# A change to a kernel

A Trainium2 kernel in raw Bass. Each change is traced through the code before it is run; then its result is given, and at the end why.

## The inputs

From the reference program:

~~~python
D_MODEL = 1024
BATCH = 1
SEQ = 256
DEPTH = 1
MEM_LEN = 256
DIFF_HEADS = 4
DIFF_HEAD_DIM = 64
DIFF_WIDTH = DIFF_HEADS * 2 * DIFF_HEAD_DIM
MOBA_HEADS = 8
MOBA_HEAD_DIM = 64
MOBA_WIDTH = MOBA_HEADS * MOBA_HEAD_DIM
MIX_WIDTH = DIFF_WIDTH + MOBA_WIDTH
MOBA_BLOCK = 256
MOBA_TOPK = 3
Q_BLOCK = 128
ROPE_THETA = 500000.0
ROT_DIM = 64 // 4
MEM_HEADS = 4
MEM_HEAD_DIM = D_MODEL // MEM_HEADS
N_EXPERTS = 32
TOP_K = 4
D_FF = D_MODEL
SWIGLU_ALPHA = 1.702
SWIGLU_LIMIT = 7.0
LN_EPS = 1e-5
RMS_EPS = 1e-5
DEEPNORM_ALPHA = (2.0 * DEPTH) ** 0.25
DEEPNORM_BETA = (8.0 * DEPTH) ** -0.25
kernel_name = "hybrid_diffattn_moba_memxattn_moe_deepnorm"
~~~

The reference program's inputs, by name, type and shape:

~~~text
x: float32 [1, 256, 1024]
mem: float32 [1, 256, 1024]
w_in: float32 [1, 1024, 3072]
diff_lambda_q1: float32 [1, 64]
diff_lambda_k1: float32 [1, 64]
diff_lambda_q2: float32 [1, 64]
diff_lambda_k2: float32 [1, 64]
diff_subln_g: float32 [1, 128]
w_mix_out: float32 [1, 1024, 1024]
ln1_g: float32 [1, 1024]
ln1_b: float32 [1, 1024]
mem_ln_g: float32 [1024]
mem_ln_b: float32 [1024]
w_mem_q: float32 [1, 1024, 1024]
w_mem_kv: float32 [1, 1024, 2048]
w_mem_o: float32 [1, 1024, 1024]
ln2_g: float32 [1, 1024]
ln2_b: float32 [1, 1024]
w_router: float32 [1, 1024, 32]
b_router: float32 [1, 32]
w_mlp1: float32 [1, 32, 1024, 2048]
b_mlp1: float32 [1, 32, 2048]
w_mlp2: float32 [1, 32, 1024, 1024]
b_mlp2: float32 [1, 32, 1024]
ln3_g: float32 [1, 1024]
ln3_b: float32 [1, 1024]
~~~

## The kernel

This version passes the check below. Parts that the changes do not touch are left out, as marked.

~~~python
from contextlib import ExitStack
import math
import numpy as np
import concourse.bass as bass
from concourse import mybir
F32 = mybir.dt.float32
F32R = mybir.dt.float32r
BF16 = mybir.dt.bfloat16
I32 = mybir.dt.int32
ALU = mybir.AluOpType
ACT = mybir.ActivationFunctionType
AX = mybir.AxisListType
ds = bass.ds
P = 128
D = 1024
S = 256
NT = S // P
KC = D // P
HD = 64
MAPS = 16
GROUP = 4
SEG = 3 * P
SCALE = HD ** -0.5
MEM_HEADS = 4
MEM_SCALE = (D // MEM_HEADS) ** -0.5
ROT = 8
E = 32
TOPK = 4
SLOTS = 64
# ... lines 30 to 33 left out
ALPHA = 2.0 ** 0.25
LAMBDA_INIT = 0.2
# ... lines 36 to 42 stand in the diff
BY_TILE = [(t, q) for t in range(NT) for q in range(2)]
BY_HALF = [(t, q) for q in range(2) for t in range(NT)]
C_ID, C_IOTA, C_HOT, C_MASK, C_COS, C_SIN, C_TRI = 0, 128, 192, 225, 609, 625, 641
C_KEPT, C_TRIG_END, C_END = 225, 641, 769
BLOCKS = [("in", b) for b in range(6)] + [("kv", 2), ("kv", 3), ("out", 0), ("out", 1), ("kv", 0), ("kv", 1),
# ... lines 48 to 65 left out
    plan, used, by_age = {}, [0] * 8, list(range(8))
# ... lines 67 to 79 left out
    take([("S", m) for m in range(6)] + tiles("mq"))
    take([("S", 6), ("S", 7)], without(tiles("mq")))
# ... lines 82 to 84 left out
    take([("S", m) for m in range(8, 14)] + tiles("vm", 1))
# ... lines 86 to 108 left out
def decoder_layer(nc, a):
    plan, bank_jobs = plan_banks()
    w_dram = {"in": a["w_in"][0], "kv": a["w_mem_kv"][0], "out": a["w_mix_out"][0],
              "q": a["w_mem_q"][0], "o": a["w_mem_o"][0]}
    with ExitStack() as ctx:
        def sb(name, shape, dt=F32):
            return ctx.enter_context(nc.sbuf_tensor(name, shape, dt))
        def sem(name):
            return ctx.enter_context(nc.semaphore(name))
        banks = [ctx.enter_context(nc.psum_tensor(f"bank{i}", [P, 512], F32)) for i in range(8)]
        live = sb("live", [P, 6144])
# ... lines 120 to 125 left out
        rT = live[:, 0:2048].rearrange("p (c n) -> p c n", c=KC)
# ... lines 127 to 130 left out
        lg = live[:, 2560:2560 + NT * E].rearrange("p (t e) -> p t e", t=NT)
        best = live[:, 2624:2624 + NT * 8].rearrange("p (t e) -> p t e", t=NT)
        route = live[:, 2640:2640 + 4 * NT * E].rearrange("p (a t e) -> p a t e", a=4, t=NT)
        mask_b = live[:, 2896:2896 + NT * E // 2].bitcast(BF16).rearrange("p (t e) -> p t e", t=NT)
        h2 = live[:, 4096:6144].rearrange("p (t n) -> p t n", t=NT)
        h_parts = live[:, 0:3072].bitcast(BF16).rearrange("p (t j n) -> p t j n", t=NT, j=3)
        x_e = live[:, 3072:3584].rearrange("p (c n) -> p c n", c=KC)
# ... lines 138 to 144 stand in the diff
        bias_parts, b2 = bias_home[0:96, :], bias_home[96:P, :].bitcast(F32)
        pick = sb("pick", [P, NT, SLOTS], BF16)
        ident_b = sb("ident_b", [P, P], BF16)
        hot = sb("hot", [96, SLOTS], BF16)
        turned_weights = sb("turned_weights", [P, S])
        const = sb("const", [P, C_KEPT])
        pos = sb("pos", [P, NT, E + 1])
        wt = sb("wt", [P, NT, E])
        stats = sb("stats", [P, 2, 2, 6])
        mv_ln = sb("mv_ln", [P, 8, 2])
        ln_s = sb("ln_s", [P, 8, 2])
        small = sb("small", [P, 16])
        half = small[:, 14:15]
# ... lines 158 to 162 left out
        mem_s = turned_weights[:, 128:160].rearrange("p (a h t) -> p a h t", a=4, h=MEM_HEADS)
        ident = const[:, C_ID:C_ID + P]
# ... lines 165 to 170 stand in the diff
        qT = at_place("qT", [P, 4, S], F32, 4)
        kT = at_place("kT", [P, 4, S], F32, 4, 4096)
# ... lines 173 to 183 left out
        gb = at_place("gb", [P, 2, D], F32, 21)
        h = at_place("h", [P, NT, D], F32, 22)
        last_gb = at_place("last_gb", [P, 2, D], F32, 2)
        last_hidT = at_place("last_hidT", [P, 512], F32, 4)
# ... lines 188 to 214 left out
        drained = [sem(f"bank_drained{i}") for i in range(8)]
        x_in, h_in = [sem(f"x_in{i}") for i in range(UNITS)], sem("h_in")
# ... lines 217 to 219 left out
        gb_in, last_gb_in = sem("gb_in"), sem("last_gb_in")
        small_in, bias_in, router_in, b2_in = sem("small_in"), sem("bias_in"), sem("router_in"), sem("b2_in")
        unit_in = [sem(f"unit_in{i}") for i in range(RAW)]
        high_ready, low_ready = sem("high_ready"), sem("low_ready")
        unit_used = sem("unit_used")
# ... lines 225 to 232 stand in the diff
        var_ready, rstd_ready, ln_ready = sem("var_ready"), sem("rstd_ready"), sem("ln_ready")
# ... lines 234 to 239 left out
        part_ready = [sem(f"part_ready{t}") for t in range(NT)]
        rest_ready = [sem(f"rest_ready{t}") for t in range(NT)]
        sweeps_ready = sem("sweeps_ready")
        first_half_in, piece_in = [sem(f"first_half_in{i}") for i in range(HALVES)], [sem(f"piece_in{i}") for i in range(HALVES)]
        up_used, down_used = sem("up_used"), sem("down_used")
        before_last_half_in, last_half_in = ([sem(f"{name}{u}") for u in range(2)] for name in ("before_last_half_in", "last_half_in"))
        hot_ready, hot_used = sem("hot_ready"), sem("hot_used")
        pick_ready, pick_w_ready = sem("pick_ready"), sem("pick_w_ready")
        gathered, x_e_ready = sem("gathered"), sem("x_e_ready")
        up_done, up_read = sem("up_done"), sem("up_read")
# ... lines 250 to 257 left out
        def bank_for(pe, *name):
            b, n = plan[name]
            if n:
                pe.wait_ge(drained[b], n)
            return banks[b]
# ... lines 263 to 266 left out
        def wait_filled(eng, *name):
            b, n = plan[name]
            eng.wait_ge(filled[b], n + 1)
            return banks[b]
# ... lines 271 to 276 left out
        def wait_unit_used(eng, u):
            blk, q = u // UNITS, u % UNITS
            if q < UNITS - 1:
                eng.wait_ge(unit_used, (UNITS - 1) * blk + q + 1)
            else:
                wait_filled(eng, *last_job[blk])
        def expert_src(e, k):
            if k < UPS:
                rows = a["w_mlp1"][0, ds(e, 1), 4 * P * k:4 * P * (k + 1), :]
                return rows.rearrange("a (p c) n -> p (a c n)", c=4)
            return a["w_mlp2"][0, ds(e, 1), :, :].rearrange("a (p c) n -> p (a c n)", c=8)
        def slot(at):
# ... lines 289 to 294 stand in the diff
            def load_unit(u):
                tensor, cb = BLOCKS[u // UNITS]
                q = u % UNITS
# ... lines 298 to 301 left out
            def load_gains(gain, bias):
                sp.dma_start(gb[:, 0, :], row(gain)).then_inc(gb_in, 16)
                sp.dma_start(gb[:, 1, :], row(bias)).then_inc(gb_in, 16)
            for q in range(UNITS):
# ... lines 306 to 308 left out
                else:
                    for c, landed in enumerate((first_in, unit_in[0])):
                        sp.dma_start(w_raw[:, 0, c, :], w_dram["in"][P * c:P * (c + 1), 0:512]).then_inc(landed, 16)
# ... lines 312 to 318 left out
            def load_small():
# ... lines 320 to 323 left out
                sp.dma_start(router_in_rows[:, :, :], a["w_router"]).then_inc(router_in, 16)
# ... lines 325 to 331 stand in the diff
                    wait_filled(sp, "S", 15)
                    wait_drained(sp, "S", 15)
                    sp.wait_ge(folded_ready, 1)
                    sp.wait_ge(roped, 4)
                    sp.wait_ge(o_ready, 1)
                    sp.wait_ge(squared, 8)
                elif place == 6:
# ... lines 339 to 361 stand in the diff
                part = slice(8192 * half // 2, 8192 * (half + 1) // 2)
                sp.dma_start(slot(at)[:, part], expert_src(e, k)[:, part]).then_inc((piece_in if half else first_half_in)[at], 16)
            def load_up(e, before, parity):
                for k in range(UPS):
                    if k:
                        sp.wait_ge(up_done, before + 1)
                    else:
                        sp.wait_ge(up_used, before * 3 + 2)
                    load(e, k, 3 * parity + k)
            def load_up_halves(e, before, parity):
                for n in range(2 * UPS):
                    if n < 3:
                        sp.wait_ge(up_used, before * 3 + n + 1)
                    else:
                        sp.wait_ge(up_done, before + 1)
                    load_half(e, n // 2, 3 * parity + n // 2, n % 2)
            def load_down(e, before, parity):
                sp.wait_ge(down_done, before + 1)
                load(e, UPS, 3 * parity + UPS)
            def load_down_halves(e, before, parity):
                sp.wait_ge(down_used, before + 1)
# ... lines 383 to 392 stand in the diff
                if u == RAW + 1:
# ... lines 394 to 399 left out
                if u == 33:
                    sp.wait_ge(ln_ready, 4)
# ... lines 402 to 405 left out
                        sp.dma_start(bias_f[E * i:E * (i + 1), :], a["b_mlp1"][0]).then_inc(bias_in, 16)
# ... lines 407 to 417 stand in the diff
                    load_up(sp.snap(2 * i + parity + 4), sp.snap(2 * i + parity + 2), parity)
                    load_down(sp.snap(2 * i + parity + 3), sp.snap(2 * i + parity + 1), 1 - parity)
            sp.wait_ge(sweeps_ready, 1)
            sweeps = sp.value_load(sweeps_i[0:1, 0:1], min_val=1, max_val=S // SLOTS)
            more = sp.value_load(sweeps_i[0:1, 1:2], min_val=0, max_val=S // SLOTS - 1)
# ... lines 423 to 467 left out
            def step(ins):
                steps[0] += 1
                ins.then_inc(pool_step, 1)
                pool.wait_ge(pool_step, steps[0])
# ... lines 472 to 484 left out
        def _(pe):
# ... lines 486 to 706 left out
            project_rows(14, left_o, (("mo", 0, 0), ("mo", 0, 1)), mem_outputs)
# ... lines 708 to 719 stand in the diff
                for c in chunks:
                    if c % 4 == 0:
                        wait_drained(pe, "rT", t, c // 4)
                    mm = pe.matmul(b[:, 0:E], rT[:, c, P * t:P * (t + 1)], router_g[:, c, :],
                                   start=(c == 0), stop=(c == KC - 1))
# ... lines 725 to 755 stand in the diff
            pe.matmul(b[:, 0:E], tri_b[:, :], mask_b[:, 1, :], start=False, stop=True)
# ... lines 757 to 765 stand in the diff
                pe.wait_ge(drained[i], bank_jobs[i])
            def gather():
                for c in range(KC):
                    for n in range(6):
                        t, part = n // 3, n % 3
                        at = 4 * P * (c // 4) + c % 4
                        mm = pe.matmul(xg[:, SLOTS * c:SLOTS * (c + 1)], h_parts[:, t, part, at:at + 4 * P - 3:4],
                                       pick[:, t, :], start=(n == 0), stop=(n == 5))
                mm.then_inc(gathered, 1)
            def scatter(first=False, last=False):
                weights, rows_out = (last_back, last_y) if last else (back, y_e)
# ... lines 777 to 794 left out
            def add_down_bias(t):
                pe.wait_ge(wtT_ready, 1)
                pe.wait_ge(b2_in, 16)
                for g in range(2):
                    mm = pe.matmul(acc[t][g][:, :], wtT[:, P * t:P * (t + 1)], b2[:, 512 * g:512 * (g + 1)],
                                   start=False, stop=False)
                return mm
            def turn_picks(n):
                pe.wait_ge(pick_w_ready, n)
                for t in range(NT):
                    mm = pe.transpose(xg[:, P * t:P * (t + 1)], pick_w[:, t, :], ident)
                mm.then_inc(turned, 1)
            def turn_hidden(n, to):
                pe.wait_ge(hid_ready, n)
                for q in range(4):
                    mm = pe.transpose(to[:, P * q:P * (q + 1)], glu[:, q:512:4], ident)
# ... lines 811 to 817 stand in the diff
                    for g in range(2):
                        mm = pe.matmul(up[j][64 * g:64 * g + SLOTS, :], hot[:, :], columns(bias_parts, j, g),
                                       start=True, stop=False)
                        if first and j == 0 and g == 0:
                            mm.then_inc(turned, 1)
                mm.then_inc(hot_used, 1)
                def scatter_two_ago():
                    pe.wait_ge(y_ready, earlier[0])
                    pe.wait_ge(back_ready, earlier[1])
# ... lines 827 to 842 stand in the diff
                            mm = pe.matmul(up[j][64 * g:64 * g + SLOTS, :], x_e[:, k, :], columns(row, j, g),
# ... lines 844 to 849 stand in the diff
                        turn_weights()
                    if k == 3 and weights:
                        pe.wait_ge(wtT_ready, 1)
                    if k == 3 and earlier is not None:
                        turn_hidden(earlier[1], ty)
                        turn_picks(earlier[1])
                    if tokens and k % 2 and k < KC - 1:
                        add_tokens(k // 2)
                    if bias and k in (3, 5):
                        add_down_bias(k // 4)
            def gather_next(n):
# ... lines 861 to 874 stand in the diff
                        for g in range(2):
                            col = D * (4 * u + c) + 512 * g
                            mm = pe.matmul(to[64 * g:64 * g + SLOTS, :],
                                           stationary[:, P * c + 64 * u:P * c + 64 * u + SLOTS],
                                           slot(at)[:, col:col + 512],
                                           start=(u == 0 and c == 0), stop=(u == 1 and c == 3))
                    mm.then_inc(down_done if u else down_used, 1)
# ... lines 882 to 931 stand in the diff
        @block.scalar
        def _(act):
            def bias_part(i):
# ... lines 935 to 939 left out
                act.activation(bias_parts[rows, :], bias_f[rows, :], ACT.Copy)\
                    .then_inc(bias_cast if i < 2 else bias_split, 1)
            def copy_rows(name, dst, tiles):
                for t, q in tiles:
                    b = wait_filled(act, name, t, q)
                    act.activation(dst[:, 4 * q:4 * q + 4, P * t:P * (t + 1)],
                                   b[:, :].rearrange("p (c n) -> p c n", c=4), ACT.Copy).then_inc(drained_by(name, t, q), 1)
            units = [0]
            def split(count):
                for _ in range(count):
                    u = units[0]
                    units[0] += 1
                    act.wait_ge(unit_in[u % RAW], 16 * (u // RAW + 1))
                    if u >= SPLIT:
                        wait_unit_used(act, u - SPLIT)
                    act.activation(w_high[:, (u + 2) % SPLIT], w_raw[:, u % RAW], ACT.Copy).then_inc(high_ready, 1)
# ... lines 956 to 1091 left out
            copy_mem_probs(2)
            split_pair(1)
# ... lines 1094 to 1128 stand in the diff
            h_part(2, 0)
            h_part(2, 1)
            def sigmoids(n):
                act.wait_ge(glu_ready, n)
                act.activation(sig, glu, ACT.Sigmoid, scale=SW_ALPHA).then_inc(sig_ready, 1)
            def copy_hidden(n, src, dst):
                act.wait_ge(hid_turned, n)
                act.activation(dst, src, ACT.Copy).then_inc(hidT_ready, 1)
            def copy_result(n, src, dst):
                act.wait_ge(down_done, n)
                act.activation(dst, src, ACT.Copy).then_inc(y_ready, 1)
            sigmoids(1)
            act.wait_ge(gathered, 2)
# ... lines 1142 to 1180 left out
        def _(dve):
            steps = [0]
            def step(ins):
                steps[0] += 1
                ins.then_inc(dve_step, 1)
                dve.wait_ge(dve_step, steps[0])
            def copy_rows(name, dst, tiles):
                for t, q in tiles:
                    b = wait_filled(dve, name, t, q)
                    dve.tensor_copy(dst[:, 4 * q:4 * q + 4, P * t:P * (t + 1)],
                                    b[:, :].rearrange("p (c n) -> p c n", c=4)).then_inc(drained_by(name, t, q), 1)
            units, turns = [0], [0]
            def split(count):
                for _ in range(count):
                    u = units[0]
                    units[0] += 1
                    dve.wait_ge(high_ready, u + 1)
                    dve.tensor_tensor(w_low[:, u % RAW], w_raw[:, u % RAW], w_high[:, (u + 2) % SPLIT].bitcast(F32),
                                      ALU.subtract).then_inc(low_ready, 1)
# ... lines 1200 to 1203 left out
            def split_rows(name, dst, tiles):
                for t, q in tiles:
                    b = wait_filled(dve, name, t, q)
                    at = (slice(4 * q, 4 * q + 4), slice(P * t, P * (t + 1)))
# ... lines 1208 to 1211 left out
            def variance(n):
                step(dve.bn_aggr(mv_ln[:, n, :], stats[:, n % 2, :, :].rearrange("p a b -> p (a b)")))
                dve.tensor_scalar(ln_s[:, n, 0:1], mv_ln[:, n, 1:2], EPS / ALPHA ** 2 if n >= 6 else EPS, None, ALU.add).then_inc(var_ready, 1)
            def apply_norm(n, x, src, gb=gb):
                halves = [slice(0, 512), slice(512, D)]
                for q in range(2):
                    step(dve.scalar_tensor_tensor(out=x[:, halves[q]], in0=src[q], scalar=mv_ln[:, n, 0:1],
                                                  in1=gb[:, 0, halves[q]], op0=ALU.subtract, op1=ALU.mult))
                    if q == 0:
# ... lines 1221 to 1236 stand in the diff
                                         op0=ALU.mult, op1=ALU.add).then_inc(drained_by("lg", t), 1)
                wait_drained(dve, "lg", t)
                dve.wait_ge(rstd_ready, 4 + t + 1)
                step(dve.scalar_tensor_tensor(out=lg[:, t, :], in0=lg[:, t, :], scalar=ln_s[:, 4 + t, 1:2],
                                              in1=folded[:, 1, :], op0=ALU.mult, op1=ALU.add))
                step(dve.max(best[:, t, :], lg[:, t, :]))
                step(dve.memset(best[:, t, TOPK:8], 3e38))
                step(dve.match_replace(route[:, 0, t, :], best[:, t, :], lg[:, t, :], -BIG))
                dve.tensor_tensor(mask_b[:, t, :], route[:, 0, t, :], lg[:, t, :], ALU.not_equal).then_inc(mask_ready, 1)
            def place(t):
                b = wait_filled(dve, "rank", t)
                dve.wait_ge(mask_ready, t + 1)
                ins = dve.scalar_tensor_tensor(out=pos[:, t, 0:E], in0=b[:, 0:E], scalar=1.0, in1=mask_b[:, t, :],
                                               op0=ALU.add, op1=ALU.mult)
                if t == 0:
                    ins.then_inc(drained_by("rank", 0), 1)
                    wait_drained(dve, "rank", 0)
# ... lines 1254 to 1260 stand in the diff
                dve.scalar_tensor_tensor(out=x, in0=x, scalar=ALPHA, in1=b[:, :], op0=ALU.mult, op1=ALU.add)\
                    .then_inc(drained_by(name, cb, t), 1)
# ... lines 1263 to 1295 left out
                    dve.tensor_tensor(scores[:, g % 2, i, :], b[:, 0:SEG], mask, ALU.add).then_inc(drained_by("S", m), 1)
# ... lines 1297 to 1310 left out
            def mix_group(g):
# ... lines 1312 to 1319 left out
                for i, t, at in parts:
                    p0 = scores[:, g % 2, i, at]
                    last = dve.scalar_tensor_tensor(out=p0, in0=p0, scalar=recips[:, g, t, i:i + 1],
# ... lines 1323 to 1399 left out
            for t in range(NT):
                for j in range(4):
                    o = mem_o[:, t, P * j:P * (j + 1)]
                    last = dve.scalar_tensor_tensor(out=o, in0=o, scalar=rms[:, 2, 4 * t + j:4 * t + j + 1], in1=sub_g[:, :],
# ... lines 1404 to 1463 left out
            def copy_picks(to):
                dve.tensor_copy(to[:, :, :], banks[3][:, 0:S].rearrange("p (t n) -> p t n", t=NT)).then_inc(back_ready, 1)
            def mark(e):
                dve.tensor_copy(hot[:, :], const[0:96, ds(C_HOT + e, 1)].broadcast_to([96, SLOTS])).then_inc(hot_ready, 1)
            dve.wait_ge(bias_split, 1)
            mark(0)
# ... lines 1470 to 1503 stand in the diff
                step(dve.tensor_scalar(small[:, 8 + i:9 + i], small[:, 8:9], float(SLOTS * i), small[:, 7 + i:8 + i],
                                       ALU.is_gt, ALU.add))
            dve.tensor_copy(sweeps_i[:, 0:1], small[:, 11:12])
            step(dve.tensor_scalar(small[:, 13:14], small[:, 11:12], -1.0, None, ALU.add))
            dve.tensor_copy(sweeps_i[:, 1:2], small[:, 13:14]).then_inc(sweeps_ready, 1)
            dve.wait_ge(route_exp, 1)
            step(dve.tensor_tensor(route[:, 2], route[:, 2], route[:, 1], ALU.mult))
            step(dve.tensor_reduce(small[:, 2:4], route[:, 2], AX.X, ALU.add))
            step(dve.reciprocal(small[:, 4:6], small[:, 2:4]))
            for t in range(NT):
# ... lines 1514 to 1528 stand in the diff
                    nxt = dve.snap(now + 1)
                    dve.wait_ge(gathered, now)
# ... lines 1531 to 1536 left out
                    dve.wait_ge(up_done, now)
# ... lines 1538 to 1576 left out
def kernel(**inputs):
# ... lines 1578 to 1580 left out
    arrays, args = {}, {}
    for name in _INS:
# ... lines 1583 to 1586 left out
        args[name] = nc.dram_tensor(f"in_{name}", x.shape, mybir.dt.from_np(x.dtype), kind="ExternalInput").ap()
    for name in ("ln2_g", "ln2_b"):
        cols = np.ascontiguousarray(np.asarray(inputs[name])[0].reshape(KC, P).T)
        arrays[f"in_{name}_cols"] = cols
        args[name + "_cols"] = nc.dram_tensor(f"in_{name}_cols", cols.shape, F32, kind="ExternalInput").ap()
# ... lines 1592 to 1597 stand in the diff
    args["out"] = nc.dram_tensor("out", (1, S, D), F32, kind="ExternalOutput").ap()
    decoder_layer(nc, args)
    return _run(nc, [arrays], core_ids=[0]).results[0]["out"]
~~~

## The check

Each version is built for the chip and then run in the instruction-level simulator with its race detector on. The run must end, and the outputs must be finite and agree with the reference within bounds. A version can fail by a data race, a semaphore race, a deadlock, NaN or inf, wrong values, a read of memory that it has not written, or a refusal by the build. The simulator fills memory that was never written with NaN and refuses most reads of bytes that still belong to an earlier tile.

## Change 1, to the kernel above

~~~diff
--- before.py
+++ after.py
@@ -36,7 +36,8 @@
 BIG = 1e30
 UPS, HALVES = 2, 6
 NHALF = 2 * HALVES
-EARLY = {12: [0], 33: [2], 38: [4], 42: [6], 57: [8]}
+EARLY = {12: 0, 33: 2, 38: 4, 42: 6, 57: 8}
+EARLY_LOADS = [1, 1, 1, 1, 1, 2, 1, 1, 2, 2, 2, 1]
 UNITS = 4
 RAW = 8
 SPLIT = 6
@@ -138,7 +139,6 @@
         back = live[:, 3584:3840].rearrange("p (t n) -> p t n", t=NT)
         pick_w = live[:, 3840:4096].rearrange("p (t n) -> p t n", t=NT)
         pick_first = live[:, 3840:3968].rearrange("p (t n) -> p t n", t=NT)
-        first_rows = live[:, 1536:2048]
         y_e, glu, hidT, lin = (live[:, 4096 + 512 * i:4608 + 512 * i] for i in range(4))
         sig = y_e
         bias_home = sb("bias_home", [P, 2 * FF], BF16)
@@ -165,6 +165,7 @@
         iota = const[:, C_IOTA:C_IOTA + SLOTS]
         ring = sb("ring", [P, 2 * NHALF, 2048])
         ring_at = nc.sbuf_base - (2 * NHALF) * 8192
+        token_cols = sb("token_cols", [P, 2, KC])
         def at_place(name, shape, dt, place, skip=0):
             return nc.alloc_sbuf_tensor_at(name, shape, dt, offset=ring_at + 8192 * place + skip)
         qk_raw = at_place("qk_raw", [P, NT, 2, 512], F32, 3)
@@ -225,8 +226,9 @@
         left_high = sem("left_high")
         bias_split = sem("bias_split")
         sums_ready, folded_ready = sem("sums_ready"), sem("folded_ready")
-        first_ready, x_half_ready = sem("first_ready"), sem("x_half_ready")
-        first_summed, first_low_half, first_high_half = sem("first_summed"), sem("first_low_half"), sem("first_high_half")
+        first_ready, x_even, x_odd = sem("first_ready"), sem("x_even"), sem("x_odd")
+        minus_ready, centred, token_cols_in = sem("minus_ready"), sem("centred"), sem("token_cols_in")
+        early_in, first_used, third_in = [sem(f"early_in{i}") for i in range(NHALF)], sem("first_used"), sem("third_in")
         wt_ready, wt_turned, wtT_ready = sem("wt_ready"), sem("wt_turned"), sem("wtT_ready")
         bias_cast, bias_rest = sem("bias_cast"), sem("bias_rest")
         pool_step, dve_step = sem("pool_step"), sem("dve_step")
@@ -289,6 +291,8 @@
             return ring[:, 4 * at:4 * at + 4, :].rearrange("p a n -> p (a n)")
         def take_part(eng, part, t):
             eng.tensor_tensor(h2[:, t, :], h2[:, t, :], h_parts[:, t, part, :], ALU.subtract).then_inc(rest_ready[t], 1)
+        def first_tokens(c):
+            return banks[3 + 4 * (c % 2)][:, SLOTS * (c // 2):SLOTS * (c // 2 + 1)]
         block = ctx.enter_context(nc.Block())
         @block.sync
         def _(sp):
@@ -325,7 +329,7 @@
                 for i, name in enumerate(("ln2_g", "ln2_b")):
                     sp.dma_start(cols2[:, i, :], a[name + "_cols"]).then_inc(router_in, 16)
                 sp.dma_start(b_router[:, :], row(a["b_router"])).then_inc(router_in, 16)
-            def free_place(place):
+            def free_places(place):
                 if place == 2:
                     wait_filled(sp, "Tmk", 1)
                 elif place == 4:
@@ -339,23 +343,21 @@
                     wait_filled(sp, "PVT", 3)
                 elif place == 8:
                     wait_filled(sp, "kmT", 1, 3)
-                elif place == 12:
-                    wait_unit_used(sp, 63)
                 elif place == 10:
+                    sp.wait_ge(bias_split, 1)
+                elif place == 11:
                     wait_filled(sp, "PM", 3)
-                    sp.wait_ge(bias_split, 1)
-                elif place == 14:
-                    wait_unit_used(sp, 59)
-                elif place == 18:
-                    wait_unit_used(sp, 61)
-                elif place == 16:
-                    wait_unit_used(sp, 63)
-                elif place == 20:
-                    wait_unit_used(sp, 63)
-                    sp.wait_ge(ln_ready, 12)
                 elif place == 22:
                     sp.wait_ge(h1_moved, NT)
                     sp.wait_ge(tables_moved, 2)
+                elif place in (14, 18):
+                    wait_unit_used(sp, 59)
+                elif place in (16, 19):
+                    wait_unit_used(sp, 61)
+                elif place in (12, 17, 20):
+                    wait_unit_used(sp, 63)
+                elif place == 21:
+                    sp.wait_ge(ln_ready, 12)
             def load(e, k, at):
                 sp.dma_start(slot(at), expert_src(e, k)).then_inc(piece_in[at], 16)
             def load_half(e, k, at, half):
@@ -383,10 +385,11 @@
                 load_half(e, UPS, 3 * parity + UPS, 0)
                 sp.wait_ge(down_done, before + 1)
                 load_half(e, UPS, 3 * parity + UPS, 1)
-            def prefetch(places):
-                for place in places:
-                    free_place(place)
-                    load_half(place // 12, place % 12 // 4, place // 4, place // 2 % 2)
+            def prefetch(place, count=2):
+                free_places(place)
+                part = slice(2048 * (place % 4), 2048 * (place % 4 + count))
+                sp.dma_start(slot(place // 4)[:, part], expert_src(place // 12, place % 12 // 4)[:, part])\
+                    .then_inc(early_in[place // 2], 16)
             for u in range(RAW, UNITS * len(BLOCKS)):
                 wait_unit_used(sp, u - RAW)
                 load_unit(u)
@@ -407,11 +410,33 @@
                 if u == 56:
                     sp.wait_ge(ln_ready, 8)
                     load_gains(a["ln2_g"], a["ln2_b"])
-                prefetch(EARLY[u] if u in EARLY else [])
-            prefetch([10, 22, 14, 18, 12, 16, 20])
+                if u in EARLY:
+                    prefetch(EARLY[u])
+                if u == 59:
+                    prefetch(10, 1)
+            sp.dma_start(token_cols[:, :, :], a["ln2_token_cols"]).then_inc(token_cols_in, 16)
+            prefetch(11, 1)
+            prefetch(22)
+            prefetch(14)
+            prefetch(18, 1)
+            prefetch(16, 1)
+            prefetch(19, 1)
+            prefetch(12)
+            prefetch(17, 1)
+            prefetch(20, 1)
+            for quarter, used, landed in ((0, first_used, third_in), (1, up_used, first_half_in[0])):
+                sp.wait_ge(used, 1)
+                part = slice(2048 * quarter, 2048 * (quarter + 1))
+                sp.dma_start(slot(0)[:, part], expert_src(2, 0)[:, part]).then_inc(landed, 16)
+            sp.wait_ge(up_used, 2)
+            load_half(2, 0, 0, 1)
+            prefetch(21, 1)
+            sp.wait_ge(up_used, 3)
+            load_half(2, 1, 1, 0)
+            sp.wait_ge(up_done, 1)
+            load_half(2, 1, 1, 1)
             sp.dma_start(b2[:, :], a["b_mlp2"][0]).then_inc(b2_in, 16)
-            for e in range(2, 4):
-                load_up_halves(e, e - 2, e - 2)
+            load_up_halves(3, 1, 1)
             load_down(2, 0, 0)
             with sp.Fori(0, E // 2 - 4) as i:
                 for parity in range(2):
@@ -708,12 +733,6 @@
             def turn_sums(t, q):
                 wait_drained(pe, "mo", q, t)
                 turn_rows("rT", h2, t, q)
-            def between(c):
-                if c == 2:
-                    turn_sums(0, 0)
-                    turn_sums(1, 0)
-                elif c == 5:
-                    turn_sums(0, 1)
             pe.wait_ge(tables_moved, 2)
             def logits(t, chunks):
                 b = bank_for(pe, "lg", t)
@@ -725,31 +744,26 @@
                 if chunks[-1] == KC - 1:
                     mm.then_inc(filled_by("lg", t), 1)
             def gather_first(t):
-                for i in range(2):
-                    for q in range(2):
-                        at = 512 * q + S * i
-                        mm = pe.matmul(banks[3 + 4 * i][64 * q:64 * q + SLOTS, 0:S], pick_first[:, t, :], h2[:, t, at:at + S],
-                                       start=(t == 0), stop=(t == 1))
+                for c in range(KC):
+                    at = 4 * P * (c // 4) + c % 4
+                    mm = pe.matmul(first_tokens(c), h2[:, t, at:at + 4 * P - 3:4], pick_first[:, t, :],
+                                   start=(t == 0 and c < 2), stop=(t == 1 and c >= KC - 2), skip_group_check=True)
                 return mm
-            def turn_first():
-                pe.wait_ge(first_low_half, 1)
-                pe.wait_ge(first_high_half, 1)
-                for i in range(4):
-                    mm = pe.transpose(banks[3][:, P * i:P * (i + 1)], first_rows[:, i:512:4], ident)
-                mm.then_inc(gathered, 1)
+            def between(c):
+                if c == 2:
+                    turn_sums(0, 0)
+                    turn_sums(1, 0)
+                elif c == 3:
+                    turn_sums(0, 1)
+                elif c == 6:
+                    logits(0, range(0, 4))
             project_rows(15, left_o, (("mo", 1, 0), ("mo", 1, 1)), by_tile=True, between=between)
-            logits(0, range(0, 2))
+            logits(0, range(4, KC))
             turn_sums(1, 1)
-            logits(0, range(2, KC))
             logits(1, range(KC))
             b = bank_for(pe, "rank", 0)
             pe.wait_ge(mask_ready, 1)
             pe.matmul(b[:, 0:E], tri_b[:, :], mask_b[:, 0, :], start=True, stop=True).then_inc(filled_by("rank", 0), 1)
-            pe.wait_ge(drained[3], bank_jobs[3])
-            pe.wait_ge(first_ready, 1)
-            pe.wait_ge(ln_ready, 10)
-            bank_for(pe, "Y", 1, 1)
-            gather_first(0)
             b = bank_for(pe, "rank", 1)
             pe.wait_ge(mask_ready, 2)
             pe.matmul(b[:, 0:E], ones_b[:, :], mask_b[:, 0, :], start=True, stop=False)
@@ -757,9 +771,13 @@
             pe.matmul(b[:, E:2 * E], ones_b[:, :], mask_b[:, 0, :], start=True, stop=False)
             pe.matmul(b[:, E:2 * E], ones_b[:, :], mask_b[:, 1, :], start=False, stop=True)\
                 .then_inc(filled_by("rank", 1), 1)
-            pe.wait_ge(first_ready, 2)
-            pe.wait_ge(ln_ready, 12)
-            gather_first(1).then_inc(first_summed, 1)
+            pe.wait_ge(drained[3], bank_jobs[3])
+            bank_for(pe, "Y", 1, 1)
+            for t in range(NT):
+                pe.wait_ge(first_ready, t + 1)
+                pe.wait_ge(centred, t + 1)
+                mm = gather_first(t)
+            mm.then_inc(gathered, 1)
             up, ty, xg = banks[0:2], banks[2], banks[3]
             acc = [[banks[4 + 2 * t + g] for g in range(2)] for t in range(NT)]
             for i in range(2):
@@ -811,7 +829,10 @@
                 mm.then_inc(hid_turned, 1)
             def columns(rows, j, g):
                 return rows[:, 1024 * j:1024 * (j + 1)].rearrange("p (m a n) -> p m a n", a=2, n=8)[:, :, g, :]
-            def up_stage(n, at, loads, first_loads=None, earlier=None, first=False, first_sum=False, weights=False, bias=False, tokens=False, scatter_first=False):
+            def wait_early(half):
+                pe.wait_ge(early_in[half], 16 * EARLY_LOADS[half])
+            def up_stage(n, at, loads=None, first_loads=None, earlier=None, first=False, first_sum=False, weights=False, bias=False,
+                         tokens=False, scatter_first=False, early=False, quarter_in=None):
                 pe.wait_ge(hot_ready, n)
                 pe.wait_ge(up_read, n)
                 for j in range(2):
@@ -827,16 +848,24 @@
                     scatter(first=first_sum)
                 if scatter_first:
                     scatter_two_ago()
-                if first:
-                    turn_first()
-                pe.wait_ge(x_half_ready if first else x_e_ready, n)
+                if not first:
+                    pe.wait_ge(x_e_ready, n)
                 for k in range(KC):
-                    if k % 4 == 0 and first_loads:
-                        pe.wait_ge(first_half_in[at + k // 4], first_loads)
-                    if k % 4 == (2 if first_loads else 0):
-                        pe.wait_ge(piece_in[at + k // 4], loads)
-                    if first and k == 4:
-                        pe.wait_ge(x_e_ready, 1)
+                    if early:
+                        if k % 2 == 0:
+                            wait_early(2 * at + k // 2)
+                    else:
+                        if k == 0 and quarter_in is not None:
+                            pe.wait_ge(quarter_in, 16)
+                        elif k == (0 if quarter_in is None else 1) or k == 4:
+                            if first_loads:
+                                pe.wait_ge(first_half_in[at + k // 4], first_loads)
+                        if k % 4 == (2 if first_loads else 0):
+                            pe.wait_ge(piece_in[at + k // 4], loads)
+                    if first and k % 2:
+                        pe.wait_ge(x_odd, k // 2 + 1)
+                    elif first:
+                        pe.wait_ge(x_even if k < KC - 2 else x_e_ready, k // 2 + 1 if k < KC - 2 else 1)
                     for j in range(2):
                         for g in range(2):
                             row = slot(at + k // 4)[:, 2 * FF * (k % 4):2 * FF * (k % 4 + 1)]
@@ -844,6 +873,8 @@
                                            start=False, stop=(k == KC - 1))
                     if k % 2:
                         mm.then_inc(up_used if k < KC - 1 else up_done, 1)
+                    elif first and k == 0:
+                        mm.then_inc(first_used, 1)
                     if k == 1 and earlier is not None and earlier[0] is not None and not scatter_first:
                         scatter_two_ago()
                     if k == 1 and weights:
@@ -861,14 +892,16 @@
                 pe.wait_ge(pick_ready, n)
                 pe.wait_ge(back_ready, n)
                 gather()
-            def down_stage(n, at, loads, to, first_loads=None, stationary=hidT, between=None, halves=(None, None)):
+            def down_stage(n, at, loads, to, first_loads=None, stationary=hidT, between=None, halves=(None, None), early=False):
                 pe.wait_ge(hidT_ready, n)
                 for u in range(2):
                     for c in range(4):
                         if c == 0 and halves[u] is not None:
                             pe.wait_ge(halves[u], 16)
                         if c == (0 if halves[u] is None else 2):
-                            if first_loads and u == 0:
+                            if early:
+                                wait_early(2 * at + u)
+                            elif first_loads and u == 0:
                                 pe.wait_ge(first_half_in[at], first_loads)
                             else:
                                 pe.wait_ge(piece_in[at], loads)
@@ -882,50 +915,50 @@
                     if u == 0 and between:
                         between()
             ups, downs = [3 * parity for parity in range(2)], [3 * parity + UPS for parity in range(2)]
-            up_stage(1, ups[0], 16, 16, first=True)
+            up_stage(1, ups[0], first=True, early=True)
             pe.wait_ge(drained[2], bank_jobs[2])
             for t in range(NT):
                 pe.wait_ge(part_ready[t], 3)
             gather_next(1)
-            up_stage(2, ups[1], 16, 16, earlier=(None, 1), weights=True)
+            up_stage(2, ups[1], earlier=(None, 1), weights=True, early=True)
             gather_next(2)
-            down_stage(1, downs[0], 16, ty, 16)
-            up_stage(3, ups[0], 32, 32, earlier=(1, 2), first_sum=True)
+            down_stage(1, downs[0], None, ty, early=True)
+            up_stage(3, ups[0], 16, 16, earlier=(1, 2), first_sum=True, quarter_in=third_in)
             gather_next(3)
-            down_stage(2, downs[1], 16, ty, 16)
-            up_stage(4, ups[1], 32, 32, earlier=(2, 3), bias=True)
+            down_stage(2, downs[1], None, ty, early=True)
+            up_stage(4, ups[1], 16, 16, earlier=(2, 3), bias=True)
             gather_next(4)
-            down_stage(3, downs[0], 32, ty)
+            down_stage(3, downs[0], 16, ty)
             pe.wait_ge(sweeps_ready, 1)
             more = pe.value_load(sweeps_i[0:1, 1:2], min_val=0, max_val=S // SLOTS - 1)
             with pe.Fori(0, pe.snap(more * (E // 2) + (E // 2 - 4))) as i:
                 for parity in range(2):
                     n = pe.snap(2 * i + (5 + parity))
                     two_ago, one_ago = pe.snap(2 * i + (3 + parity)), pe.snap(2 * i + (4 + parity))
-                    up_stage(n, ups[parity], pe.snap(16 * i + 48), earlier=(two_ago, one_ago))
+                    up_stage(n, ups[parity], pe.snap(16 * i + 32), earlier=(two_ago, one_ago))
                     gather_next(n)
-                    down_stage(one_ago, downs[1 - parity], pe.snap(16 * i + (48 if parity else 32)), ty)
+                    down_stage(one_ago, downs[1 - parity], pe.snap(16 * i + (32 if parity else 16)), ty)
             of_end = [pe.snap(more * E + (E - i)) for i in range(6)]
-            loads = pe.snap(more * (8 * E) + 8 * E)
-            up_stage(of_end[3], ups[0], pe.snap(loads - 16), 48, earlier=(of_end[5], of_end[4]), tokens=True)
+            loads = pe.snap(more * (8 * E) + (8 * E - 16))
+            up_stage(of_end[3], ups[0], pe.snap(loads - 16), 32, earlier=(of_end[5], of_end[4]), tokens=True)
             gather_next(of_end[3])
-            down_stage(of_end[4], downs[1], pe.snap(loads - 32), ty, 32)
-            up_stage(of_end[2], ups[1], pe.snap(loads - 16), 48, earlier=(of_end[4], of_end[3]))
+            down_stage(of_end[4], downs[1], pe.snap(loads - 32), ty, 16)
+            up_stage(of_end[2], ups[1], pe.snap(loads - 16), 32, earlier=(of_end[4], of_end[3]))
             gather_next(of_end[2])
-            down_stage(of_end[3], downs[0], pe.snap(loads - 16), ty, 32)
-            up_stage(of_end[1], ups[0], loads, 64, earlier=(of_end[3], of_end[2]))
+            down_stage(of_end[3], downs[0], pe.snap(loads - 16), ty, 16)
+            up_stage(of_end[1], ups[0], loads, 48, earlier=(of_end[3], of_end[2]))
             gather_next(of_end[1])
-            down_stage(of_end[2], downs[1], pe.snap(loads - 16), ty, 48)
-            up_stage(of_end[0], ups[1], loads, 64, earlier=(of_end[2], of_end[1]), scatter_first=True)
+            down_stage(of_end[2], downs[1], pe.snap(loads - 16), ty, 32)
+            up_stage(of_end[0], ups[1], loads, 48, earlier=(of_end[2], of_end[1]), scatter_first=True)
             pe.wait_ge(back_ready, of_end[0])
             turn_picks(of_end[0])
-            down_stage(of_end[1], downs[0], loads, ty, 48, between=lambda: turn_hidden(of_end[0], up[0]),
+            down_stage(of_end[1], downs[0], loads, ty, 32, between=lambda: turn_hidden(of_end[0], up[0]),
                        halves=before_last_half_in)
             def scatter_before():
                 pe.wait_ge(y_ready, of_end[1])
                 pe.wait_ge(back_ready, of_end[0])
                 scatter()
-            down_stage(of_end[0], downs[1], loads, up[1], 64, last_hidT, between=scatter_before, halves=last_half_in)
+            down_stage(of_end[0], downs[1], loads, up[1], 48, last_hidT, between=scatter_before, halves=last_half_in)
             pe.wait_ge(y_ready, of_end[0])
             pe.wait_ge(back_ready, pe.snap(more * E + (E + 1)))
             scatter(last=True)
@@ -1094,35 +1127,39 @@
             copy_mem_probs(3)
             split_pair(2)
             split_pair(3)
-            split(4)
-            assert units[0] == UNITS * len(BLOCKS)
             for t in range(NT):
                 act.activation(h2[:, t, :], h[:, t, :], ACT.Copy).then_inc(h1_moved, 1)
             act.wait_ge(folded_ready, 1)
             act.activation(late_tables, tables_early[:, :, :], ACT.Copy).then_inc(tables_moved, 1)
             act.activation(ranks_late[:, :, :], ranks_early[:, :, :], ACT.Copy).then_inc(tables_moved, 1)
-            copy_rows("rT", rT, [(0, 0), (1, 0), (0, 1), (1, 1)])
+            split(4)
+            assert units[0] == UNITS * len(BLOCKS)
+            def centre(t):
+                act.wait_ge(minus_ready, t + 1)
+                act.activation(h2[:, t, :], h2[:, t, :], ACT.Identity, bias=small[:, 6 + t:7 + t]).then_inc(centred, 1)
+            copy_rows("rT", rT, [(0, 0), (1, 0), (0, 1)])
+            centre(0)
+            copy_rows("rT", rT, [(1, 1)])
+            centre(1)
             def h_part(part, t):
                 if part:
                     act.wait_ge(rest_ready[t], part)
                 else:
                     act.wait_ge(ln_ready, 8 + 2 * (t + 1))
-                    wait_filled(act, "lg", 1)
                 act.activation(h_parts[:, t, part, :], h2[:, t, :], ACT.Copy)\
                     .then_inc(part_ready[t], 1)
             def take_tokens():
                 act.activation(x_e[:, :, :], banks[3][:, :].rearrange("p (c n) -> p c n", c=KC), ACT.Copy).then_inc(x_e_ready, 1)
-            h_part(0, 0)
-            act.wait_ge(first_summed, 1)
-            act.activation(first_rows[:, 0:S], banks[3][:, 0:S], ACT.Copy).then_inc(first_low_half, 1)
-            act.wait_ge(gathered, 1)
-            for q in range(2):
-                act.activation(x_e[:, 4 * q:4 * q + 4, :], banks[3][:, :].rearrange("p (c a n) -> p a c n", c=4, a=2)[:, q, :, :],
-                               ACT.Copy).then_inc(x_e_ready if q else x_half_ready, 1)
             act.wait_ge(best_ready, 1)
             for t in range(NT):
                 last = act.activation(route[:, 2, t, :], lg[:, t, :], ACT.Exp, bias=small[:, t:t + 1], scale=1.0)
             last.then_inc(route_exp, 1)
+            act.wait_ge(token_cols_in, 16)
+            act.wait_ge(gathered, 1)
+            for c in range(0, KC, 2):
+                act.activation(x_e[:, c, :], first_tokens(c), ACT.Identity, bias=token_cols[:, 1, c:c + 1],
+                               scale=token_cols[:, 0, c:c + 1]).then_inc(x_even if c < KC - 2 else x_e_ready, 1)
+            h_part(0, 0)
             h_part(0, 1)
             h_part(1, 0)
             h_part(1, 1)
@@ -1221,16 +1258,11 @@
                         dve.wait_ge(rstd_ready, n + 1)
                     dve.scalar_tensor_tensor(out=x[:, halves[q]], in0=x[:, halves[q]], scalar=ln_s[:, n, 1:2],
                                              in1=gb[:, 1, halves[q]], op0=ALU.mult, op1=ALU.add).then_inc(ln_ready, 1)
-            def centre(t, q):
+            def normalise(t, q):
                 x = h2[:, t, 512 * q:512 * (q + 1)]
-                wait_filled(dve, "rT", t, q)
-                step(dve.scalar_tensor_tensor(out=x, in0=x, scalar=mv_ln[:, 4 + t, 0:1], in1=gb[:, 0, 512 * q:512 * (q + 1)],
-                                              op0=ALU.subtract, op1=ALU.mult))
-            def stretch(t, q):
-                x = h2[:, t, 512 * q:512 * (q + 1)]
-                dve.wait_ge(rstd_ready, 4 + t + 1)
-                dve.scalar_tensor_tensor(out=x, in0=x, scalar=ln_s[:, 4 + t, 1:2], in1=gb[:, 1, 512 * q:512 * (q + 1)],
-                                         op0=ALU.mult, op1=ALU.add).then_inc(ln_ready, 1)
+                step(dve.scalar_tensor_tensor(out=x, in0=x, scalar=ln_s[:, 4 + t, 1:2], in1=gb[:, 0, 512 * q:512 * (q + 1)],
+                                              op0=ALU.mult, op1=ALU.mult))
+                dve.tensor_tensor(x, x, gb[:, 1, 512 * q:512 * (q + 1)], ALU.add).then_inc(ln_ready, 1)
             def token_logits(t):
                 b = wait_filled(dve, "lg", t)
                 dve.scalar_tensor_tensor(out=lg[:, t, :], in0=folded[:, 0, :], scalar=small[:, 6 + t:7 + t], in1=b[:, 0:E],
@@ -1254,7 +1286,8 @@
                 else:
                     step(ins)
             def choose_first(t):
-                dve.tensor_scalar(pick_first[:, t, :], iota, pos[:, t, 0:1], None, ALU.is_equal).then_inc(first_ready, 1)
+                dve.tensor_scalar(pick_first[:, t, :], iota, pos[:, t, 0:1], ln_s[:, 4 + t, 1:2], ALU.is_equal, ALU.mult)\
+                    .then_inc(first_ready, 1)
             def residual(name, cb, t, h=h):
                 b = wait_filled(dve, name, cb, t)
                 x = h[:, t, 512 * cb:512 * (cb + 1)]
@@ -1470,34 +1503,33 @@
             dve.memset(small[:, 12:13], 0.0).then_inc(up_read, 1)
             dve.wait_ge(h1_moved, NT)
             first_halves(4, "mo", h2)
-            dve.wait_ge(gb_in, 96)
             for t in range(NT):
                 residual("mo", 1, t, h2)
                 wait_drained(dve, "mo", 1, t)
                 step(half_stats(4 + t, 1, h2[:, t, 512:1024]))
                 variance(4 + t)
-                dve.tensor_scalar(small[:, 6 + t:7 + t], mv_ln[:, 4 + t, 0:1], -1.0, None, ALU.mult)
-                centre(t, 0)
-                if t == 0:
-                    stretch(0, 0)
-                    centre(0, 1)
-                    stretch(0, 1)
-            centre(1, 1)
+                dve.tensor_scalar(small[:, 6 + t:7 + t], mv_ln[:, 4 + t, 0:1], -1.0, None, ALU.mult).then_inc(minus_ready, 1)
+                dve.wait_ge(minus_ready, t + 1)
             dve.wait_ge(tables_moved, 2)
             token_logits(0)
-            stretch(1, 0)
+            token_logits(1)
             place(0)
             choose_first(0)
-            token_logits(1)
-            stretch(1, 1)
             place(1)
             choose_first(1)
             dve.tensor_scalar(small[:, 0:NT], best[:, :, 0], -1.0, None, ALU.mult).then_inc(best_ready, 1)
             step(dve.tensor_tensor(route[:, 1], route[:, 0], lg[:, :, :], ALU.not_equal))
-            dve.wait_ge(first_summed, 1)
-            dve.tensor_copy(first_rows[:, S:2 * S], banks[7][:, 0:S]).then_inc(first_high_half, 1)
             b = wait_filled(dve, "rank", 1)
             dve.tensor_reduce(small[:, 8:9], b[:, E:2 * E], AX.X, ALU.max).then_inc(drained_by("rank", 1), 1)
+            dve.wait_ge(token_cols_in, 16)
+            dve.wait_ge(gathered, 1)
+            for c in range(1, KC, 2):
+                dve.tensor_scalar(x_e[:, c, :], first_tokens(c), token_cols[:, 0, c:c + 1],
+                                  token_cols[:, 1, c:c + 1], ALU.mult, ALU.add).then_inc(x_odd, 1)
+            dve.wait_ge(gb_in, 96)
+            for t in range(NT):
+                for q in range(2):
+                    normalise(t, q)
             wait_drained(dve, "rank", 1)
             step(dve.tensor_scalar(small[:, 9:10], small[:, 8:9], float(SLOTS), 1.0, ALU.is_gt, ALU.add))
             for i in (2, 3):
@@ -1514,15 +1546,14 @@
                 last = dve.tensor_scalar(wt[:, t, 0:E], route[:, 2, t, :], small[:, 4 + t:5 + t], 1.0 / ALPHA, ALU.mult, ALU.mult)
             last.then_inc(wt_ready, 1)
             step(dve.tensor_scalar(pos[:, :, E:E + 1], pos[:, :, 0:1], -float(SLOTS), None, ALU.add))
-            dve.wait_ge(gathered, 1)
             for part in range(2):
                 for t in range(NT):
                     dve.wait_ge(part_ready[t], part + 1)
                     take_part(dve, part, t)
-            for t in range(NT):
-                dve.wait_ge(part_ready[t], 3)
             dve.wait_ge(sweeps_ready, 1)
             sweeps = dve.value_load(sweeps_i[0:1, 0:1], min_val=1, max_val=S // SLOTS)
+            for t in range(NT):
+                dve.wait_ge(part_ready[t], 3)
             with dve.Fori(0, sweeps) as s:
                 with dve.Fori(0, E) as e:
                     now = dve.snap(s * E + e + 1)
@@ -1592,6 +1623,9 @@
     cols = np.ascontiguousarray(np.asarray(inputs["x"])[0].reshape(S, KC, P).transpose(2, 1, 0))
     arrays["in_x_cols"] = cols
     args["x_cols"] = nc.dram_tensor("in_x_cols", cols.shape, F32, kind="ExternalInput").ap()
+    cols = np.stack([np.asarray(inputs[name])[0].reshape(2, P, 4).transpose(1, 0, 2).reshape(P, KC) for name in ("ln2_g", "ln2_b")], axis=1)
+    arrays["in_ln2_token_cols"] = np.ascontiguousarray(cols)
+    args["ln2_token_cols"] = nc.dram_tensor("in_ln2_token_cols", cols.shape, F32, kind="ExternalInput").ap()
     c = shape_constants()
     arrays["in_const"] = c
     args["const"] = nc.dram_tensor("in_const", c.shape, F32, kind="ExternalInput").ap()
~~~

### Trace

1. Hunks in order.
   - `EARLY`, `EARLY_LOADS`: prefetch table and DMA counts per half slot.
   - `first_rows` alias goes; `token_cols` [P,2,8] F32 comes.
   - Semaphores: `x_even`, `x_odd`, `minus_ready`, `centred`, `token_cols_in`, `early_in[12]`, `first_used`, `third_in` come; five go.
   - `first_tokens`: banks 3 and 7.
   - SP: `free_places`, `prefetch`, tail loads for expert 2.
   - PE: `between`, `gather_first`, rank order, `up_stage`/`down_stage` waits, load counts.
   - ACT: `h1_moved` and table copies ahead of `split(4)`, `centre`, even chunks of `x_e`.
   - DVE: `normalise`, `choose_first` with rstd, odd chunks of `x_e`, moved waits.
   - Host: `ln2_token_cols`.

2. Do `EARLY_LOADS` match the prefetches? Half = place//2. Places 0, 2, 4, 6, 8 give one load to each of halves 0–4. Places 10 and 11 give half 5 two. 12 gives half 6 one, 14 half 7 one, 16+17 half 8 two, 18+19 half 9 two, 20+21 half 10 two, 22 half 11 one. The list reads 1,1,1,1,1,2,1,1,2,2,2,1. Each wait asks for the full sum, so two DMAs on one semaphore cannot satisfy it halfway. The columns also fit: place 17 gives `2048*1` to `2048*2` of slot 4, and a pair from 16 starts at 0.

3. Are the places free? `w_raw[:, u % RAW]` has 4 KiB units, two to a place. Last tenants at raw indices 0..7 are 56..63, consistent with 14 waiting for 59, 16 for 61, 17 for 63. `w_high[:, (u + 2) % SPLIT]` holds 58,59 / 60,61 / 62,63 in three places, matching 18, 19, 20. The old list released 16 at 63 and 18 at 61 for whole pairs, which agrees with this layout. `gb` is 8 KiB at place 21 and waits `ln_ready` 12. Places 10 and 11 split the old joint wait; the placement of the bias staging is left out, though 2048 F32 columns are just one place.

4. Can SP stall on `bias_split` at u=59? Units up to 59 are then issued. ACT's bias parts precede its final `split(4)` of units 60–63 and no printed line makes them need unit 60. No cycle is visible.

5. Expert 2 reloads. PE increments `first_used` after k=0, `up_used` after k=1, 3, 5, and `up_done` after k=7. SP loads quarter 0 after `first_used` 1, quarter 1 after `up_used` 1, half 1 after `up_used` 2, slot 1 after 3 and `up_done` 1. Each overwrites rows already read. Stage 3 waits `third_in` 16 at k=0, `first_half_in[0]` 16 at k=1, `piece_in[0]` 16 at k=2, `first_half_in[1]` at 4, `piece_in[1]` at 6. Every row is covered. `prefetch(21, 1)` sits among these; it needs only DVE's normalise, which needs `gathered` 1, already done before stage 1.

6. Steady counts. `piece_in[0]`: expert 2 gives 16, expert 4 gives 32. Stage n=5, i=0 waits `16*0+32`. Expert 3's down load gives `piece_in[5]` 16, and parity 0 waits 16; expert 4's gives `piece_in[2]` 32, parity 1 waits 32. End, one sweep: `loads = 240`. Expert 28 is the 14th counted load on slot 0: 224 = `loads - 16`. Expert 27's down is 13th: 208 = `loads - 32`. Expert 30 is 15th: 240. `first_half_in` loses one 16 everywhere, 48 to 32 and 64 to 48. All agree.

7. Accumulation in banks 3 and 7. t=0, c=0 starts bank 3, c=1 starts bank 7. The PSUM page of the Trainium skill says a start clears the bits of the whole bank in the written quadrants, and a matmul without it overwrites where the bit is clear. So c=2..7 overwrite at t=0 and t=1 adds. No second start comes. Before it stand `drained[3]` in full and `bank_for("Y", 1, 1)`. The rank jobs cannot be behind these waits circularly, since DVE drains them without the gather.

8. Values. Chunk c covers column `512*(c//4) + 4p + c%4`; the host's `reshape(2, P, 4).transpose(1, 0, 2)` gives the same. `pick_first` carries rstd, h2 carries h minus mean, then gain and bias: a layer norm. Empty slots become the bias instead of zero, but are finite and belong to no token. The operands are F32 on both sides of the matmul, with 128 stationary columns and 64 moving.

9. Is h2 centred too soon? `centre(0)` follows ACT's copies of rT (0,0) and (0,1), whose `wait_filled` shows both transposes done. `centre(1)` follows (1,0) and (1,1). DVE's statistics precede `minus_ready`. Logits use uncentred rT and `token_logits` subtracts the mean through `folded`, as before. PE waits `centred` t+1.

10. `x_e`: ACT reads bank 3, DVE bank 7, so no bank is shared. PE waits `x_even` 1, 2, 3 and `x_e_ready` 1 for k=0, 2, 4, 6; `x_odd` 1..4 for k=1, 3, 5, 7. ACT overwrites `x_e` only after `gathered` 2, issued after stage 1. Bank 7's readers end before k=7, long before the first scatter.

11. Removed waits. `h_part(0, t)` lost `wait_filled lg 1`, yet ACT now waits `gathered` 1, which PE signals after all logits and rank matmuls; rT may be overwritten. `lg`, `route` and `mask_b` sit in 2560:2928, under part 2 of tile 1, which needs `rest_ready[1]` 2, after DVE's routing work. `normalise` reads h2 after `gathered`, covering ACT's write and PE's reads; its first op is stepped before the in-place add. `glu` and `lin` overlay h2, and DVE still waits `part_ready` 3 before the loop.

12. Deadlock through `logits(0, range(0, 4))` inside `between(6)`? It needs rT (0,0), transposed at c=2 and copied by ACT after `split(4)`. Unit 63's split needs unit 57 used, long past. `lg` 0 needs its bank drained; the plan is left out. Its bank already stayed open across `turn_sums(1, 1)`, which fits. If it were the bank of the filling `mo` job this would hang, but an oldest-first plan points away from it.

13. `h1_moved` and the table copies now precede the waits in `split(4)`, which ordered them behind unit 57's use. Earlier tenants of `live` 4096:6144 and of the tables' destination are left out. `split_pair(3)` still stands ahead and follows the attention outputs. Nothing printed shows an open reader.

14. Space and semaphores. Ring 196608 plus live 24576 is 221184 bytes. Printed others: 4096+256+256+128+1024+900+264+256+96+64+64+64 = 7472. Total 228656, leaving 720 of 229376 (if the whole 224 KiB is available) before the left-out tensors. `token_cols` takes 64; the total cannot be closed. It is allocated after `ring_at` is computed, so aliases do not shift. Semaphores grow by a net 15 or so.

15. Weighing. All counts, flags and overlays traced agree. The riskiest new access is ACT's in-place centring of h2, closed by the `wait_filled` in its rT copies and by `pe.wait_ge(centred, t + 1)`. Residual risk lies in the earlier `h1_moved` copies, the unseen bank plan and space. The forecast is that the version passes.

Verdict before the run: it passes the check (chance of passing: 75 in 100).

### Result

The version passed the check. It also gave the right result on a Trainium2 chip.

## Why change 1 passed

A near version failed with a data race:

~~~text
PsumBankConflict: PSUM bank conflict (core 0): Activation READ(bank3) and the earlier DVE READ(bank3) both use PSUM bank 3, partitions 0-31, and nothing orders them: the earlier instruction is DVE instruction #302 and engine Activation is only synchronized with DVE instructions through #296.
[cut]
~~~

From that version to this one:

~~~diff
--- before.py
+++ after.py
@@ -292,4 +292,6 @@
         def take_part(eng, part, t):
             eng.tensor_tensor(h2[:, t, :], h2[:, t, :], h_parts[:, t, part, :], ALU.subtract).then_inc(rest_ready[t], 1)
+        def first_tokens(c):
+            return banks[3 + 4 * (c % 2)][:, SLOTS * (c // 2):SLOTS * (c // 2 + 1)]
         block = ctx.enter_context(nc.Block())
         @block.sync
@@ -745,6 +747,6 @@
                 for c in range(KC):
                     at = 4 * P * (c // 4) + c % 4
-                    mm = pe.matmul(banks[3][:, SLOTS * c:SLOTS * (c + 1)], h2[:, t, at:at + 4 * P - 3:4], pick_first[:, t, :],
-                                   start=(t == 0 and c == 0), stop=(t == 1 and c == KC - 1), skip_group_check=True)
+                    mm = pe.matmul(first_tokens(c), h2[:, t, at:at + 4 * P - 3:4], pick_first[:, t, :],
+                                   start=(t == 0 and c < 2), stop=(t == 1 and c >= KC - 2), skip_group_check=True)
                 return mm
             def between(c):
@@ -771,4 +773,5 @@
                 .then_inc(filled_by("rank", 1), 1)
             pe.wait_ge(drained[3], bank_jobs[3])
+            bank_for(pe, "Y", 1, 1)
             for t in range(NT):
                 pe.wait_ge(first_ready, t + 1)
@@ -1155,5 +1158,5 @@
             act.wait_ge(gathered, 1)
             for c in range(0, KC, 2):
-                act.activation(x_e[:, c, :], banks[3][:, SLOTS * c:SLOTS * (c + 1)], ACT.Identity, bias=token_cols[:, 1, c:c + 1],
+                act.activation(x_e[:, c, :], first_tokens(c), ACT.Identity, bias=token_cols[:, 1, c:c + 1],
                                scale=token_cols[:, 0, c:c + 1]).then_inc(x_even if c < KC - 2 else x_e_ready, 1)
             h_part(0, 0)
@@ -1522,5 +1525,5 @@
             dve.wait_ge(gathered, 1)
             for c in range(1, KC, 2):
-                dve.tensor_scalar(x_e[:, c, :], banks[3][:, SLOTS * c:SLOTS * (c + 1)], token_cols[:, 0, c:c + 1],
+                dve.tensor_scalar(x_e[:, c, :], first_tokens(c), token_cols[:, 0, c:c + 1],
                                   token_cols[:, 1, c:c + 1], ALU.mult, ALU.add).then_inc(x_odd, 1)
             dve.wait_ge(gb_in, 96)
~~~

The riskiest change is that ACT and DVE now build `x_e` at the same time. Both wait for `gathered` 1, then read PSUM with no order between them.

In the near version both loops read `banks[3][:, SLOTS * c:SLOTS * (c + 1)]`. The checker reported ACT's and DVE's reads of bank 3 as unordered. The likely pair is one even-chunk read and one odd-chunk read. Disjoint columns do not help: the Trainium skill's PSUM page says two engines in the same bank and quadrant at once collide, read against read included.

Here `banks[3 + 4 * (c % 2)]` puts chunks 0, 2, 4, 6 in bank 3 for ACT and 1, 3, 5, 7 in bank 7 for DVE, each in columns 0:256. The reads may still overlap in time, but in different banks.

Two other changes come with the split:
- `start=(t == 0 and c < 2)` clears each bank's written bits once. Later chunks overwrite, and tile 1 adds.
- `bank_for(pe, "Y", 1, 1)` holds PE until that job's bank, likely 7, is drained; the plan is not printed.

PE waits for `x_odd` 4 before k=7, so bank 7's reads end before its first scatter.

The trace in hindsight. The forecast was right. Step 10 decided it: "ACT reads bank 3, DVE bank 7, so no bank is shared". Step 7 covers the start flags and the bank wait. Step 15 still ranked the centring of `h2` as riskiest.

False steps:
- Step 1, "five go": four semaphores go, `x_half_ready`, `first_summed`, `first_low_half` and `first_high_half`; `first_ready` stays. With 19 added, the net is 15.
- Step 14, "= 7472": the listed terms add to 7468, so the total is 228652 and 724 bytes are left of 229376.

Steps 4, 12, 13 and 14 rested on left-out lines: the place of the bias parts, the bank plan, earlier tenants of `live`, and the other tensors. The pass settles these doubts for this build and its checked run.

To carry over. When work on one PSUM result is split between ScalarE and VectorE with no order between them, check that their reads fall in different banks (or quadrants), and that each bank used has its own start flag and a wait that covers its previous job.
